# A change to a kernel

A Trainium2 kernel in raw Bass. Each change is traced through the code before it is run; then its result is given, and at the end why.

## The inputs

From the reference program:

~~~python
D_MODEL = 1024
BATCH = 1
SEQ = 512
DEPTH = 1
HEAD_DIM = 64
D_ATTN = D_MODEL // 2
D_RWKV = D_MODEL - D_ATTN
D_MIX = D_ATTN + D_RWKV
N_ATTN_HEADS = D_ATTN // HEAD_DIM
N_RWKV_HEADS = D_RWKV // HEAD_DIM
DILATED_BRANCHES = ((128, 1), (512, 4), (2048, 16))
Q_BLOCK = 128
LORA_DECAY = 32
LORA_AAA = 32
LORA_MV = 32
LORA_GATE = 96
D_FF = 4 * D_MODEL
NORM_EPS = 1e-6
GN_EPS = 64e-5
N_SHIFT = 3 * D_RWKV + LORA_DECAY + LORA_AAA + LORA_GATE
N_COLS_FIRST = 3 * D_ATTN + N_SHIFT
N_COLS_REST = N_COLS_FIRST + LORA_MV
N_ATTN_HEADS_2 = 8
ATTN_WIDTH = N_ATTN_HEADS_2 * HEAD_DIM
POOL_WIDTH = D_MODEL - ATTN_WIDTH
POOL_WINDOWS = (2, 4, 8, 16)
N_POOL_GROUPS = len(POOL_WINDOWS)
POOL_GROUP = POOL_WIDTH // N_POOL_GROUPS
IN_WIDTH = 3 * ATTN_WIDTH + POOL_WIDTH
MOBA_BLOCK = 256
MOBA_TOPK = 3
QUERY_CHUNK = 32
D_FF_2 = 4 * D_MODEL
EPS = 1e-6
_drawn_inputs = setup_inputs
def setup_inputs(seed=0):
    out = dict(first_inputs(seed))
    for name, value in second_inputs(seed + 1).items():
        if name != "x":
            out[name + "_2"] = value
    return out
def setup_inputs(seed=0):
    import zlib
    import numpy as np
    out = dict(_drawn_inputs(seed))
    spreads = {}
    factors = {'decay_up': 4.921,
     'aaa_a0': 3.62,
     'gn_w': 3.133,
     'gn_b': 8.0,
     'norm_mix_2': 7.107,
     'pool_scale_2': 21.851,
     'norm_mlp_2': 19.055,
     'norm_final_2': 7.401}
    for name, (base, spread) in spreads.items():
        noise = np.random.default_rng([zlib.crc32(name.encode()), seed]).standard_normal(out[name].shape)
        drawn = base * np.exp(spread * noise) if base else spread * noise
        out[name] = __import__('jax').numpy.asarray(drawn.astype(out[name].dtype))
    for name, factor in factors.items():
        out[name] = (out[name] * factor).astype(out[name].dtype)
    return out
~~~

## The kernel

This version passes the check below. Parts that the changes do not touch are left out, as marked.

~~~python
from contextlib import ExitStack
import numpy as np
import concourse.bass as bass
from concourse import mybir
F32 = mybir.dt.float32
F32R = mybir.dt.float32r
I32 = mybir.dt.int32
ALU = mybir.AluOpType
ACT = mybir.ActivationFunctionType
AX = mybir.AxisListType.X
P = 128
S = 512
TT = S // P
D = 1024
KT = D // P
# ... lines 16 to 24 left out
GW = 256
# ... lines 26 to 44 left out
def program(nc, a, out):
    with ExitStack() as ctx:
# ... lines 47 to 65 left out
        w_raw = sb("w_raw", [P, 2, KT, GW])
# ... lines 67 to 81 left out
        tmp = sb("tmp", [P, 4, S])
# ... lines 83 to 86 left out
        with ExitStack() as s:
            r = held(s)
            h_hi = r("h_hi", [P, KT, S], F32R)
            h_lo = r("h_lo", [P, KT, S], F32R)
# ... lines 91 to 170 left out
        block_hi = w_hi[:, :, :, :].rearrange("q s k n -> q (s k n)")
        block_lo = w_lo[:, :, :, :].rearrange("q s k n -> q (s k n)")
        S1, S2, S4 = by_rows(hn_odd[:, 0:S]), by_rows(hn_odd[:, S:2 * S]), by_rows(rstd[:, :])
# ... lines 174 to 203 left out
        sm = {n: sem(n) for n in names}
        w_in = [sem("w_in_even"), sem("w_in_odd")]
# ... lines 206 to 218 left out
        G_LORA, G_RKV, G_QK1, G_V1, G_OUT1, G_FFN1 = 0, 1, 7, 11, 13, 17
        T_LORA, T_RKV, T_QK1, T_V1, T_OUT1, T_FFN1 = 0, 2, 14, 22, 26, 34
        G_U2, G_IN2, G_OUT2, G_FFN2 = 49, 51, 57, 61
# ... lines 222 to 224 left out
        RKV = (4, 0, 8, 6, 2, 10)
        PREP_IN = (G_RKV + 3, G_RKV + 5, G_QK1 + 1, G_QK1 + 3)
        N_MIX1, N_FFN1, N_MIX2, N_FFN2 = range(4)
        S_MIX1, S_FFN1, S_MIX2, S_FFN2, S_FINAL = 0, 4, 12, 20, 24
        Q_FFN1, Q_MIX2, Q_FFN2, Q_FINAL = 0, 12, 24, 32
# ... lines 230 to 238 stand in the diff
            return (T_FFN1, T_FFN2)[b] + 16 * q + 2 * u
        def square_at(b, q, u):
            return 32 * b + 8 * q + 2 * u
        def done(g):
# ... lines 243 to 254 stand in the diff
        def region(b, q, u, n):
            tile = tile_at(b, q, u)
            return ps[:, 4 + n if u % 2 else (tile + n) % 4, 0:2 * P]
        def half_slot(b, q, u, j, n):
            return tmp[:, 2 * (u % 2) + j, 2 * P * n:2 * P * (n + 1)]
# ... lines 260 to 263 left out
        def landed(g):
            twice = (G_IN2 + n for n, (kind, p) in enumerate(IN2) if kind == "qk")
            return 16 * (g // 2 + 1 + sum(t <= g and t % 2 == g % 2 for t in twice))
# ... lines 267 to 278 left out
        def _(sp):
            def load(g, src, i=None, per=0, n=GW):
                if not (i is None and g < 2):
                    sp.wait_ge(sm["w_lo_ready"], at(g - 1, i, per))
                sp.dma_start(w_raw[:, g % 2, :, 0:n], src.rearrange("(k p) n -> p k n", p=P))\
                    .then_inc(w_in[g % 2], 16)
            def load_x(c):
                sp.dma_start(xn[:, c, :], a["x"][0, rows(c), :]).then_inc(x_in[c], 16)
            def load_gain(dst, src):
                sp.dma_start(dst, src.broadcast_to([P, D])).then_inc(sm["gain_loaded"], 16)
# ... lines 289 to 295 left out
            for name, (row, n) in PAGE.items():
                if name.startswith("mu"):
                    start = {"mu": 0, "mu_wa": 1536, "mu_ag": 1568}[name]
                    src = a["mu_shift"][0, start:start + n * P].rearrange("(k p) -> k p", p=P)
                elif name == "r_k":
                    src = a[name].rearrange("o h n -> (o h n)").rearrange("(k p) -> k p", p=P)
                else:
                    src = a[name][0].rearrange("(k p) -> k p", p=P)
                sp.dma_start(page[row:row + n, :], src).then_inc(sm["page_loaded"], 16)
# ... lines 305 to 307 left out
            for m, src, row in ((0, "decay_up", 0), (1, "aaa_up", 32), (2, "gate_up", 32)):
                lines = a[src].shape[1]
                sp.wait_ge(sm["consts_built"], 2)
                sp.dma_start(lora_up[row:row + lines, m, :], a[src][0]).then_inc(sm["lora_loaded"], 16)
            for n in range(1, 6):
                load_rkv(n)
            with sp.Fori(0, 2) as i:
                load(G_QK1, w1[:, bass.ds(i * 512, GW)], i, 2)
                load(G_QK1 + 1, w1[:, bass.ds(i * 512 + GW, GW)], i, 2)
            for c in range(2):
                load(G_V1 + c, w1[:, 1024 + c * GW:1024 + (c + 1) * GW])
            def load_ffn(g, up, down, gains):
                for q in range(4):
                    for u in range(4):
                        load(g + u, up[:, q * D + u * GW:q * D + (u + 1) * GW])
                    for c in range(4):
                        load(g + 4 + c, down[q * D:(q + 1) * D, cols_of(c)])
                        if (q, c) == (3, 1):
                            gains()
                    g += 8
            load(G_OUT1, a["w_out"][0][:, 0:GW])
            sp.wait_ge(sm["o_turned"], HP)
            for c in range(1, 4):
                load(G_OUT1 + c, a["w_out"][0][:, cols_of(c)])
                if c == 2:
                    sp.wait_ge(sm["y_ready"], NB)
                    load_gain(gpost, a["norm_mix_post"][0:1, :])
                    for t in range(TT):
                        load_x(t)
                    load_gain(gpre, a["norm_ffn_pre"][0:1, :])
            def gains_mix2():
                sp.wait_ge(sm["squared"], 4 + 2 * HT)
                load_gain(gpost, a["norm_ffn_post"][0:1, :])
                load_gain(gpre, a["norm_mix_2"][0:1, :])
            def gain_final():
                sp.wait_ge(sm["squared"], 4 + 4 * HT)
                load_gain(gpre, a["norm_final_2"].rearrange("(o d) -> o d", o=1))
            load_ffn(G_FFN1, a["w_ffn_up"][0], a["w_ffn_down"][0], gains_mix2)
            w2 = a["w_in_2"][0]
            for c in range(2):
                load(G_U2 + c, w2[:, 1536 + c * GW:1536 + (c + 1) * GW])
            for n, (kind, p) in enumerate(IN2):
                g = G_IN2 + n
                if kind == "v":
                    load(g, w2[:, 1024 + p * GW:1024 + (p + 1) * GW])
                else:
                    sp.wait_ge(sm["w_lo_ready"], g - 1)
                    for k in range(2):
                        columns = slice(k * 512 + p * P, k * 512 + (p + 1) * P)
                        sp.dma_start(w_raw[:, g % 2, :, k * P:(k + 1) * P], w2[:, columns].rearrange("(k q) n -> q k n", q=P))\
                            .then_inc(w_in[g % 2], 16)
            for n in range(4):
                g, half, columns = G_OUT2 + n, (n + 1) % 2, slice(n // 2 * 512, n // 2 * 512 + 512)
                sp.wait_ge(sm["w_lo_ready"], g - 1)
                sp.dma_start(wide(w_raw, g), a["w_out_2"][0][half * 512:(half + 1) * 512, columns].rearrange("(k q) n -> q k n", q=P))\
                    .then_inc(w_in[g % 2], 16)
            sp.wait_ge(sm["p_turned"], 8 * H)
            load_gain(gpre, a["norm_mlp_2"][0:1, :])
            load_ffn(G_FFN2, a["w_up_2"][0], a["w_down_2"][0], gain_final)
            for c in range(TT):
                sp.wait_ge(sm["out_ready"], c + 1)
                sp.dma_start(out[0, rows(c), :], xn[:, c, :]).then_inc(sm["stored"], 16)
            sp.wait_ge(sm["stored"], 16 * TT)
        @blk.tensor
        def _(pe):
            mm = nc.tensor.matmul
            def product(g, tile, banks, hb, hi, lo, first=True, last=True, i=None, per=0, tper=0, between=None,
                        lower=None):
                pe.wait_ge(sm["w_lo_ready"], at(g + 1, i, per))
                for j in range(2):
                    if first and not (i is None and tile + j < 4):
                        pe.wait_ge(sm["tile_evacuated"], at(tile + j - 3, i, tper))
                    o = ps[:, banks[j], :]
                    for k in range(KT):
                        if lower is not None and j == 0:
                            pe.wait_ge(sm["hlo_ready"], lower + k + 1)
                        whi = w_hi[:, g % 2, k, j * P:(j + 1) * P]
                        wlo = w_lo[:, g % 2, k, j * P:(j + 1) * P]
                        mm(o, whi, hi[:, hb + k, :], start=first and k == 0, stop=False)
                        mm(o, whi, lo[:, hb + k, :], start=False, stop=False)
                        m = mm(o, wlo, hi[:, hb + k, :], start=False, stop=last and k == KT - 1)
                    m.then_inc(sm["mm_done"], 1)
                    if between is not None and j == 0:
                        between()
            def product_loop(g, tile, n, between=None, lower=None):
                with pe.Fori(0, n) as i:
                    for c in range(2):
                        product(g + c, tile + 2 * c, [(tile + 2 * c + j) % 4 for j in range(2)], 0, h_hi, h_lo,
                                i=i, per=2, tper=4, between=between and (lambda: between(i, c)),
                                lower=lower if c == 0 else None)
            def product_natural(g, tile):
                for c in range(2):
                    pe.wait_ge(sm["w_lo_ready"], g + c + 1)
                    for b in range(2):
                        t = tile + 2 * c + b
                        pe.wait_ge(sm["tile_evacuated"], t - 3)
                        for q in range(2):
                            o = ps[:, t % 4, q * GW:(q + 1) * GW]
                            tok = slice((2 * b + q) * P, (2 * b + q + 1) * P)
                            for k in range(KT):
                                whi, wlo = w_hi[:, (g + c) % 2, k, :], w_lo[:, (g + c) % 2, k, :]
# ... lines 409 to 412 left out
            def row_product(o, tok, g, hb, hi, lo, first, last, own=True, ks=range(KT)):
                for k in ks:
                    whi, wlo = w_hi[:, g % 2, k, :], w_lo[:, g % 2, k, :]
# ... lines 416 to 419 left out
            def natural_group(g, tile, hb, hi, lo, first=True, last=True, i=None, per=0, tper=0):
                pe.wait_ge(sm["w_lo_ready"], at(g + 1, i, per))
                for b in range(2):
                    if first:
                        pe.wait_ge(sm["tile_evacuated"], at(tile + b - 3, i, tper))
# ... lines 425 to 428 left out
            def turn_rows(n, c):
# ... lines 430 to 432 left out
                for k in range(KT):
                    m = nc.tensor.transpose(ps[:, 4 + 2 * (c % 2) + k // 4, k % 4 * P:(k % 4 + 1) * P],
                                            hn[c % 2][:, k * P:(k + 1) * P], ident[:, :])
                    if k % 4 == 3:
                        m.then_inc(sm["rows_turned"], 1)
            def last_pair(n, g, tile, part):
                for c, late in ((0, 0), (1, 0), (0, 1), (1, 1), (2, 0), (3, 0), (2, 1), (3, 1)):
                    if c == 0:
                        pe.wait_ge(sm["w_lo_ready"], g + late + 1)
                    if not late:
                        pe.wait_ge(sm["tile_evacuated"], tile + c - 3)
# ... lines 444 to 452 left out
            def half_tokens(n, o, w, half):
                for k in range(KT):
# ... lines 455 to 457 left out
                    whi, wlo = w(w_hi, k), w(w_lo, k)
                    mm(o[:, tok], whi, h_hi[:, k, tok], start=k == 0, stop=False)
                    mm(o[:, tok], whi, h_lo[:, k, tok], start=False, stop=False)
                    m = mm(o[:, tok], wlo, h_hi[:, k, tok], start=False, stop=k == KT - 1)
                return m
            def first_tiles(n, g, tile):
                for half in range(2):
                    for c in range(2):
                        pe.wait_ge(sm["w_lo_ready"], g + c + 1)
# ... lines 467 to 469 left out
                                pe.wait_ge(sm["tile_evacuated"], t - 3)
# ... lines 471 to 476 left out
                                turn_rows(n, 3)
            H_NORM = (H_MIX1, H_FFN1, H_MIX2, H_FFN2)
            def seven_products(b, q, u):
                g, tile, n = group(b, q, u), tile_at(b, q, u), seventh(b, q, u)
                low, high = slice(0, 2 * P), slice(2 * P, 4 * P)
# ... lines 482 to 532 stand in the diff
                    pe.wait_ge(sm["w_lo_ready"], g + 1)
                    for ks in (range(0, 6), range(6, 8)):
                        pe.wait_ge(sm["squared"], squares + ks[-1] + 1)
                        for c in range(TT):
                            if c % 2 == 0 and ks[0] == 0:
                                pe.wait_ge(sm["tile_evacuated"], tile + c // 2 - 3)
# ... lines 539 to 546 left out
            def out_pair(n, g, tile):
                last_pair(n, g, tile, lambda c, late: row_product(
                    ps[:, (tile + c) % 4, late * GW:(late + 1) * GW], rows(c), g + late, 0, h_hi, h_lo, True, True))
# ... lines 550 to 554 left out
            pe.wait_ge(sm["w_lo_ready"], 1)
# ... lines 556 to 581 left out
            def bonus_sum(p):
                pe.wait_ge(sm["bonus_in"], p + 1)
                mm(ps[:, 6, :], ones64[:, :], tmp[:, 1, :], start=True, stop=True).then_inc(sm["bonus_sum"], 1)
# ... lines 585 to 595 left out
            def after(name, count):
                if count > 0:
                    pe.wait_ge(sm[name], count)
# ... lines 599 to 603 left out
            def gram(i, src, done):
                for p in range(HP):
                    for e, c in ((0, 0), (1, 1), (0, 1), (1, 0)):
                        m = mm(ps[half[c], 2 + e, p * P:(p + 1) * P], src[half[e], p, tok(i, c)], kr[half[e], p, :, tok(i, c)],
                               start=True, stop=True)
                        if p == HP - 1 and c != e:
                            m.then_inc(sm[done], 1)
# ... lines 611 to 815 left out
            pe.wait_ge(sm["tile_evacuated"], T_OUT1)
# ... lines 817 to 862 left out
                    pe.wait_ge(sm["tile_evacuated"], T_IN2 + 2 * IN2.index(("qk", p)) + 2)
# ... lines 864 to 876 left out
                    pe.wait_ge(sm["tile_evacuated"], T_IN2 + 2 * IN2.index(("v", p // 2)) + 2)
# ... lines 878 to 902 left out
            def channels(n, base):
                g, tile = G_IN2 + n, T_IN2 + 2 * n
                pe.wait_ge(sm["w_lo_ready"], g + 1)
                for j in range(2):
                    pe.wait_ge(sm["tile_evacuated"], tile + j - 3)
                    o = ps[:, (tile + j) % 4, :]
                    for k in range(KT):
                        whi, wlo = (w[:, g % 2, k, j * P:(j + 1) * P] for w in (w_hi, w_lo))
# ... lines 911 to 922 left out
                        pe.wait_ge(sm["tile_evacuated"], tile + c // 2 - 3)
# ... lines 924 to 930 left out
            def mixed_step(o, c, g, hi, lo, k, first, last):
                whi, wlo = wide(w_hi, g)[:, k, :], wide(w_lo, g)[:, k, :]
# ... lines 933 to 941 left out
            def in_and_attention():
# ... lines 943 to 952 left out
                pe.wait_ge(sm["w_lo_ready"], g + 1)
                pe.wait_ge(sm["hlo_ready"], H_OUT2 + HP)
                for c in range(TT):
                    pe.wait_ge(sm["tile_evacuated"], T_OUT2 + c - 3)
# ... lines 957 to 963 left out
                pe.wait_ge(sm["w_lo_ready"], g + 1)
# ... lines 965 to 981 left out
        def _(act):
            af = nc.scalar.activation
            def split(g, i=None, per=0, n=GW):
                act.wait_ge(w_in[g % 2], at(landed(g), i, 8 * per))
                if not (i is None and g < 2):
                    act.wait_ge(sm["mm_done"], at(done(g - 1), i, 2 * per))
                af(w_hi[:, g % 2, :, 0:n], w_raw[:, g % 2, :, 0:n], ACT.Copy).then_inc(sm["w_hi_ready"], 1)
            def evacuate(g, j, tile, dst, i=None, per=0, func=ACT.Copy, scale=1.0, bank=None):
                act.wait_ge(sm["mm_done"], at(done(g) + j + 1, i, 2 * per))
                af(dst, ps[:, tile % 4 if bank is None else bank, :], func, scale=scale).then_inc(sm["tile_evacuated"], 1)
            def part(src, c, g):
                act.drain()
                af(hn[c % 2][:, 0:src.shape[-1]], src, ACT.Square, accum_out=ssq[:, c, g:g + 1]).then_inc(sm["part_squared"], 1)
# ... lines 995 to 1005 left out
            def upper(n, c):
                for b in range(2):
                    act.wait_ge(sm["rows_turned"], 8 * n + 2 * c + b + 1)
                    af(h_hi[:, 4 * b:4 * b + 4, rows(c)], by_k(ps[:, 4 + 2 * (c % 2) + b, :]), ACT.Copy).then_inc(sm["hhi_ready"], 1)
            roots = [0]
            def split_freed(n, g):
                act.wait_ge(w_in[g % 2], landed(g))
                act.wait_ge(sm["slot_free"], n)
                af(w_hi[:, g % 2, :, :], w_raw[:, g % 2, :, :], ACT.Copy).then_inc(sm["w_hi_ready"], 1)
            def norm_pair(n, g, last, twice):
# ... lines 1016 to 1031 left out
                    second_root(n, 2)
                split(g + 1)
                if twice:
                    second_root(n, 3)
                upper(n, 2)
# ... lines 1037 to 1043 stand in the diff
                block_upper(b, q, u, A11, w_raw[:, g % 2, :, 0:P], 2).then_inc(sm["wb_hi"], 1)
# ... lines 1045 to 1053 stand in the diff
                act.wait_ge(sm["squared"], at_ + j + 1)
                af(half_slot(b, q, u, j, n), region(b, q, u, 0), ACT.Copy).then_inc(sm["u_ready"], 1)
            def rest(b, q, u):
                act.wait_ge(sm["mm_done"], done(group(b, q, u)) + A22 + 1)
                af(half_slot(b, q, u, 1, 0), region(b, q, u, 0), ACT.Relu)
# ... lines 1059 to 1076 stand in the diff
                    act.wait_ge(sm["t_sum"], 3 * b + count)
                else:
                    act.wait_ge(sm["t_pool"], 2 * b + count)
                af(th[:, (1, 0, 2, 3)[n]], src, ACT.Copy).then_inc(sm["t_hi"], 1)
            def down_upper(g, half):
                act.wait_ge(w_in[g % 2], landed(g))
                act.wait_ge(sm["mm_done"], done(g - 1) + 2 * half + 2)
                k = slice(KH * half, KH * (half + 1))
                m = af(w_hi[:, g % 2, k, :], w_raw[:, g % 2, k, :], ACT.Copy)
# ... lines 1086 to 1147 stand in the diff
                        if c < 2:
                            split(g + c + 2)
                        if c == 3:
                            upper_a(b, q + 1, 0)
                            upper_sum(b, q + 1, 0, SUM2)
                            upper_sum(b, q + 1, 0, SUM1)
                        for j in range(2):
                            if q == 3:
                                act.wait_ge(sm["tile_evacuated"], tile + 2 * c + j + 1)
                                for t in (2 * j, 2 * j + 1):
                                    part((yw, xn)[b][:, t, cols_of(c)], t, c)
                            elif q == 0 and b == 0:
                                act.wait_ge(sm["mm_done"], done(g + c) + j + 1)
                                af(yw[:, 2 * j:2 * j + 2, cols_of(c)], two(ps[:, (tile + 2 * c + j) % 4, :]), ACT.Copy)\
                                    .then_inc(sm["tile_evacuated"], 1)
# ... lines 1163 to 1171 left out
            split(G_LORA, n=160)
# ... lines 1173 to 1180 left out
            af(par[:, 0:PAGE_ROWS], ps[:, 3, 0:PAGE_ROWS], ACT.Copy).then_inc(sm["par_ready"], 1)
            for j in range(2):
                act.wait_ge(sm["mm_done"], j + 1)
                act.wait_ge(sm["consts_built"], 2)
                af(zraw[:, j, 1:S + 1], ps[:, j, :], ACT.Copy).then_inc(sm["tile_evacuated"], 1)
# ... lines 1186 to 1188 left out
            def lora(p):
# ... lines 1190 to 1192 left out
                af(gT[:, p, :], ps[:, 6, :], ACT.Copy).then_inc(sm["lora_evacuated"], 1)
            def norm_square(p):
# ... lines 1195 to 1199 left out
                af(hsq[:, 0, :], tmp[:, 0, :], ACT.Square).then_inc(sm["kk_sq"], 1)
# ... lines 1201 to 1231 left out
            def natural_v(g, tile):
                for c in range(2):
                    split(g + c + 1)
                    for b in range(2):
                        act.wait_ge(sm["mm_done"], done(g + c) + b + 1)
                        af(Vn[:, 2 * b:2 * b + 2, c * GW:(c + 1) * GW],
                           ps[:, (tile + 2 * c + b) % 4, :].rearrange("p (t n) -> p t n", t=2), ACT.Copy)\
                            .then_inc(sm["tile_evacuated"], 1)
# ... lines 1240 to 1284 left out
            def weights(m):
                n, e = m // 2, m % 2
                w = (n % TT + 1) * P
                at_ = m // 8 * 8 + e * TT + n % TT
# ... lines 1289 to 1394 left out
                        .then_inc(sm["tile_evacuated"], 1)
# ... lines 1396 to 1433 left out
                act.wait_ge(sm["tile_evacuated"], tile + c + 1)
# ... lines 1435 to 1442 left out
            act.wait_ge(sm["tile_evacuated"], T_OUT2 + 4)
# ... lines 1444 to 1447 left out
                act.wait_ge(sm["tile_evacuated"], T_OUT2 + 4 + c + 1)
# ... lines 1449 to 1452 left out
                act.wait_ge(sm["tile_evacuated"], tile + c + 1)
# ... lines 1454 to 1456 left out
        def _(dve):
            v = nc.vector
            def split(g, i=None, per=0, n=GW):
                dve.wait_ge(sm["w_hi_ready"], at(g + 1, i, per))
                v.tensor_tensor(w_lo[:, g % 2, :, 0:n], w_raw[:, g % 2, :, 0:n], w_hi[:, g % 2, :, 0:n].bitcast(F32),
                                ALU.subtract).then_inc(sm["w_lo_ready"], 1)
            def lower(h, k, src):
                dve.wait_ge(sm["hhi_ready"], h + k + 1)
                v.tensor_tensor(h_lo[:, k, :], src, h_hi[:, k, :].bitcast(F32), ALU.subtract).then_inc(sm["hlo_ready"], 1)
            def inverse(at_, count):
                dve.wait_ge(sm["sd_ready"], count)
# ... lines 1468 to 1472 left out
            def lower_rows(n, c):
                for b in range(2):
                    dve.wait_ge(sm["hhi_ready"], H_NORM[n] + 2 * c + b + 1)
                    v.tensor_tensor(h_lo[:, 4 * b:4 * b + 4, rows(c)], by_k(ps[:, 4 + 2 * (c % 2) + b, :]),
                                    h_hi[:, 4 * b:4 * b + 4, rows(c)].bitcast(F32), ALU.subtract).then_inc(sm["hlo_ready"], 1)
            H_NORM = (H_MIX1, H_FFN1, H_MIX2, H_FFN2)
            def sums_ready(count, parts):
                dve.wait_ge(sm["part_squared"], count)
# ... lines 1481 to 1483 left out
            def norm_twice(n, g, sums, last):
# ... lines 1485 to 1505 left out
                split(g + 1)
# ... lines 1507 to 1509 left out
            def norm_once(n, g, sums, last):
# ... lines 1511 to 1517 left out
                split(g)
                lower_rows(n, 0)
                lower_rows(n, 1)
                last(2)
                normed(2)
                last(3)
                normed(3)
# ... lines 1525 to 1542 stand in the diff
                if step < 3:
                    dve.wait_ge(sm["u_ready"], 3 * seventh(b, q, u) + step + 1)
                else:
                    dve.drain()
                o = half_slot(b, q, u, j, half)
                v.tensor_tensor(o, o, region(b, q, u, r), ALU.add).then_inc(sm["c_added"], 1)
            def square_low(b, q, u, j):
                at_ = square_at(b, q, u) + j
                dve.wait_ge(sm["a_ready"], at_ + 1)
                dve.wait_ge(sm["square_f32"], at_ + 1)
                v.tensor_tensor(a_lo[:, 2 * u + j, :], hsq[:, j, :], a_hi[:, 2 * u + j, :].bitcast(F32), ALU.subtract)\
                    .then_inc(sm["squared"], 1)
            def sums_t():
                def banks(k):
                    return [(slice(c * P, (c + 1) * P), by_k(ps[:, 4 + 2 * c + k, :])) for c in range(2)]
                for tok, o in banks(1):
                    m = v.tensor_tensor(tf2[:, 0, :, tok], o, h_hi[:, 0:KH, 2 * P + tok.start:2 * P + tok.stop].bitcast(F32),
                                        ALU.subtract)
                m.then_inc(sm["t_sum"], 1)
                for tok, o in banks(0):
                    v.tensor_tensor(tf1[:, 0, :, tok], o, h_hi[:, 0:KH, tok].bitcast(F32), ALU.subtract)
                dve.drain()
                v.tensor_tensor(tf1[:, 0], tf1[:, 0], h_lo[:, 0:KH, 0:2 * P].bitcast(F32), ALU.subtract).then_inc(sm["t_sum"], 1)
                dve.drain()
                for tok, o in banks(1):
                    m = v.tensor_tensor(tf1[:, 1, :, tok], o, tf1[:, 0, :, tok], ALU.subtract)
                m.then_inc(sm["t_sum"], 1)
            def lower_t(b, n):
                src, at_ = ((tf1[:, 1], 1), (tf1[:, 0], 0), (tf2[:, 0], 2), (tf2[:, 1], 3))[n]
# ... lines 1572 to 1625 stand in the diff
                    for c in range(4 if q < 3 else 2):
                        if c == 3:
                            for n in (A11, SUM2, SUM1):
                                lower_block(b, q + 1, 0, n)
# ... lines 1630 to 1632 left out
                        if c < 2:
                            split(g + c + 2)
# ... lines 1635 to 1643 left out
            split(G_LORA, n=160)
# ... lines 1645 to 1649 left out
            split(G_RKV)
# ... lines 1651 to 1701 left out
            def prep_normed(p):
# ... lines 1703 to 1707 left out
                v.tensor_tensor(tmp[:, 2, :], tmp[:, 0, :], nrm, ALU.mult).then_inc(sm["kk_ready"], 1)
            def prep_last(p):
# ... lines 1710 to 1712 left out
                v.tensor_tensor(kap[:, p, :], tmp[:, 2, :], eE, ALU.mult).then_inc(sm["prep_done"], 1)
            def shift_tile(g, j):
                tile = T_RKV + 2 * (g - G_RKV) + j
                dve.wait_ge(sm["tile_evacuated"], tile + 1)
# ... lines 1717 to 1719 left out
                dve.wait_ge(sm["tile_evacuated"], j + 1)
# ... lines 1721 to 1914 left out
            def window(g):
                dve.wait_ge(sm["tile_evacuated"], T_U2 + g + 1)
                v.tensor_copy(upad[:, 0, 16:16 + S], uT[:, g, :])
                dve.drain()
                for s in range(g + 1):
                    src, dst = upad[:, s % 2, :], upad[:, (s + 1) % 2, :]
# ... lines 1921 to 1938 left out
                    .then_inc(sm["tile_evacuated"], 1)
# ... lines 1940 to 1947 left out
                    .then_inc(sm["tile_evacuated"], 1)
# ... lines 1949 to 1959 left out
                    .then_inc(sm["tile_evacuated"], 1)
# ... lines 1961 to 1987 left out
                v.tensor_tensor(o, o, ps[:, (T_OUT2 + c) % 4, :], ALU.add).then_inc(sm["tile_evacuated"], 1)
# ... lines 1989 to 1995 left out
                v.tensor_tensor(o, o, ps[:, (T_OUT2 + 4 + c) % 4, :], ALU.add).then_inc(sm["tile_evacuated"], 1)
# ... lines 1997 to 2002 left out
                v.tensor_tensor(o, o, ps[:, (tile + c) % 4, :], ALU.add).then_inc(sm["tile_evacuated"], 1)
# ... lines 2004 to 2006 left out
        def _(pool):
# ... lines 2008 to 2066 left out
            for p in range(HP):
                pool.wait_ge(sm["cum_ready"], p + 1)
                g_.tensor_tensor(lx, tmp[:, 3, :], kap[:, p, :], ALU.subtract).then_inc(sm["lx_ready"], 1)
# ... lines 2070 to 2075 left out
                g_.tensor_tensor(bh[:, p, :], bh[:, p, :], tmp[:, 2, :], ALU.mult).then_inc(sm["prep_pool"], 1)
# ... lines 2077 to 2092 left out
            def first_inverse(i):
# ... lines 2094 to 2098 left out
                g_.tensor_tensor(Rm[i % 2][:, :, :], spread(identc[:, :]), Rm[i % 2][:, :, :], ALU.subtract).then_inc(sm["r0_ready"], 1)
# ... lines 2100 to 2136 left out
            shifted_output(NB - 2)
            shifted_output(NB - 1)
            pool.drain()
            def sums_s(b, q, u):
# ... lines 2141 to 2147 stand in the diff
                g_.tensor_tensor(raw(g, 2), raw(g, 0), raw(g, 2), ALU.subtract).then_inc(sm["s_sum"], 1)
# ... lines 2149 to 2157 stand in the diff
                x = tmp[:, 2 * (u % 2) + j, :]
                g_.tensor_tensor(hsq[:, j, :], x, x, ALU.mult).then_inc(sm["square_f32"], 1)
            def ffn(b, n):
# ... lines 2161 to 2188 stand in the diff
                            sums_s(b, q, u + 2)
                    square_f32(b, q, 3, 0)
                    square_f32(b, q, 3, 1)
            pool.nop().then_inc(sm["squared"], 4)
            ffn(0, N_FFN1)
# ... lines 2194 to 2200 left out
            pool.wait_ge(sm["tile_evacuated"], T_U2 + 1)
# ... lines 2202 to 2230 left out
~~~

## The check

Each version is built for the chip and then run in the instruction-level simulator with its race detector on. The run must end, and the outputs must be finite and agree with the reference within bounds. A version can fail by a data race, a semaphore race, a deadlock, NaN or inf, wrong values, a read of memory that it has not written, or a refusal by the build. The simulator fills memory that was never written with NaN and refuses most reads of bytes that still belong to an earlier tile.

## Change 1, to the kernel above

~~~diff
--- before.py
+++ after.py
@@ -230,9 +230,9 @@
         H_MIX1, H_OUT1, H_FFN1, H_MIX2, H_OUT2, H_FFN2 = (8 * n for n in range(6))
         A11, A12, SUM2, SUM1, SUM3, SUM4, A22 = range(7)
         def seven(q):
-            return range(2 if q == 0 else 0, 4)
+            return range(4 if q else 0)
         def seventh(b, q, u):
-            return 14 * b + (u - 2 if q == 0 else 4 * q - 2 + u)
+            return 12 * b + 4 * (q - 1) + u
         def group(b, q, u):
             return (G_FFN1, G_FFN2)[b] + 8 * q + u
         def tile_at(b, q, u):
@@ -243,12 +243,15 @@
             return 2 * g + 5 * sum(group(b, q, u) < g for b in range(2) for q in range(4) for u in seven(q))
         def block_free(b, q, u, n):
             g = group(b, q, u)
-            if u == seven(q)[0]:
+            if u == 0:
                 return done(g - 1 if n < SUM3 else g)
-            return done(g - 1) + n + 1
-        def blocks(w, n, count=1):
-            at_ = (n + 4) % 8 * S
+            return done(g - 1) + (0 if n == A22 else n + 1)
+        def blocks(w, u, n, count=1):
+            at_ = (n + (u % 2 if n == A22 else 0) + 4) % 8 * S
             return by_rows(w[:, at_:at_ + count * S])
+        def block_at(b, q, u, n):
+            order = (A11, SUM2, SUM1, SUM4, A22) if u == 0 else (A22, A11, SUM2, SUM1, SUM4)
+            return 5 * seventh(b, q, u) + order.index(n) + 1
         def raw(g, part):
             k, j = ((0, 0), (1, 0), (0, 1), (1, 1))[part]
             return w_raw[:, g % 2, KH * k:KH * (k + 1), j * P:(j + 1) * P]
@@ -482,51 +485,47 @@
                 rhs = ((h_hi[:, 0:KH, low], h_lo[:, 0:KH, low]), (h_hi[:, KH:KT, low], h_lo[:, KH:KT, low]),
                        (th[:, 1, :, :], tl[:, 1, :, :]), (th[:, 0, :, :], tl[:, 0, :, :]), (th[:, 2, :, :], tl[:, 2, :, :]),
                        (h_hi[:, KH:KT, high], h_lo[:, KH:KT, high]), (th[:, 3, :, :], tl[:, 3, :, :]))
-                after_tiles = u == seven(q)[0]
                 def one(x, r, begin):
                     hi, lo = rhs[x]
                     o = region(b, q, u, r)
                     for k in range(KH):
-                        whi, wlo = blocks(block_hi, x)[:, k, :], blocks(block_lo, x)[:, k, :]
+                        whi, wlo = blocks(block_hi, u, x)[:, k, :], blocks(block_lo, u, x)[:, k, :]
                         mm(o, whi, hi[:, k, :], start=begin and k == 0, stop=False, skip_group_check=True)
                         mm(o, whi, lo[:, k, :], start=False, stop=False, skip_group_check=True)
                         m = mm(o, wlo, hi[:, k, :], start=False, stop=k == KH - 1, skip_group_check=True)
                     m.then_inc(sm["mm_done"], 1)
                 pe.wait_ge(sm["tile_evacuated"], tile - 3)
-                pe.wait_ge(sm["wb_lo"], 5 * n + 1)
+                pe.wait_ge(sm["wb_lo"], block_at(b, q, u, A11))
                 one(A11, 0, True)
-                if after_tiles:
+                if u == 0:
                     pe.wait_ge(sm["tile_evacuated"], tile - 2)
                 one(A12, 1, True)
-                pe.wait_ge(sm["wb_lo"], 5 * n + 2)
-                if q == 0 and after_tiles:
-                    pe.wait_ge(sm["t_lo"], 4 * b + 1)
+                pe.wait_ge(sm["wb_lo"], block_at(b, q, u, SUM2))
+                if (q, u) == (1, 0):
+                    pe.wait_ge(sm["t_lo"], 4 * b + 4)
                 pe.wait_ge(sm["u_ready"], 3 * n + 1)
                 one(SUM2, 0, False)
-                pe.wait_ge(sm["wb_lo"], 5 * n + 3)
-                if q == 0 and after_tiles:
-                    pe.wait_ge(sm["t_lo"], 4 * b + 2)
-                if after_tiles:
+                pe.wait_ge(sm["wb_lo"], block_at(b, q, u, SUM1))
+                if u == 0:
                     pe.wait_ge(sm["tile_evacuated"], tile - 1)
                 one(SUM1, 2, True)
-                pe.wait_ge(sm["wb_lo"], 5 * n + 4)
-                if q == 0 and after_tiles:
-                    pe.wait_ge(sm["t_lo"], 4 * b + 3)
+                pe.wait_ge(sm["w_lo_ready"], g + 1)
                 pe.wait_ge(sm["u_ready"], 3 * n + 2)
                 one(SUM3, 0, False)
-                pe.wait_ge(sm["wb_lo"], 5 * n + 5)
-                if after_tiles:
+                pe.wait_ge(sm["wb_lo"], block_at(b, q, u, SUM4))
+                if u == 0:
                     pe.wait_ge(sm["tile_evacuated"], tile)
                 one(SUM4, 3, True)
-                pe.wait_ge(sm["w_lo_ready"], g + 1)
-                if q == 0 and after_tiles:
-                    pe.wait_ge(sm["t_lo"], 4 * b + 4)
+                pe.wait_ge(sm["wb_lo"], block_at(b, q, u, A22))
                 pe.wait_ge(sm["u_ready"], 3 * n + 3)
                 one(A22, 0, False)
             def ffn(b, n, after_norm):
                 for q in range(4):
                     if q == 0:
                         first_tiles(n, group(b, 0, 0), tile_at(b, 0, 0))
+                        for u in (2, 3):
+                            t = tile_at(b, 0, u)
+                            product(group(b, 0, u), t, [(t + j) % 4 for j in range(2)], 0, h_hi, h_lo)
                     for u in seven(q):
                         seven_products(b, q, u)
                     g, tile, squares = group(b, q, 4), tile_at(b, q, 4), 4 + square_at(b, q, 0)
@@ -1037,7 +1036,7 @@
                 upper(n, 3)
             def block_upper(b, q, u, n, src, count=1):
                 act.wait_ge(sm["mm_done"], block_free(b, q, u, n + count - 1))
-                return af(blocks(block_hi, n, count), src, ACT.Copy)
+                return af(blocks(block_hi, u, n, count), src, ACT.Copy)
             def upper_a(b, q, u):
                 g = group(b, q, u)
                 act.wait_ge(w_in[g % 2], landed(g))
@@ -1045,9 +1044,11 @@
             def upper_sum(b, q, u, n):
                 act.wait_ge(sm["s_sum"], 4 * seventh(b, q, u) + {SUM1: 1, SUM2: 2, SUM3: 3, SUM4: 4}[n])
                 src = {SUM1: S1, SUM2: S2, SUM3: raw(group(b, q, u), 2), SUM4: S4}[n]
-                block_upper(b, q, u, n, src).then_inc(sm["wb_hi"], 1)
+                block_upper(b, q, u, n, src).then_inc(sm["w_hi_ready" if n == SUM3 else "wb_hi"], 1)
             def upper_a22(b, q, u):
-                block_upper(b, q, u, A22, raw(group(b, q, u), 3)).then_inc(sm["w_hi_ready"], 1)
+                g = group(b, q, u)
+                act.wait_ge(w_in[g % 2], landed(g))
+                block_upper(b, q, u, A22, raw(g, 3)).then_inc(sm["wb_hi"], 1)
             def copied(b, q, u, step):
                 at_, (product, j, n) = square_at(b, q, u), ((A11, 0, 0), (SUM2, 0, 1), (SUM3, 1, 1))[step]
                 act.wait_ge(sm["mm_done"], done(group(b, q, u)) + product + 1)
@@ -1059,18 +1060,16 @@
             def positive(b, q, u, j):
                 if j == 0:
                     act.wait_ge(sm["c_added"], 4 * seventh(b, q, u) + 4)
-                    af(tmp[:, 2 * (u % 2), :], tmp[:, 2 * (u % 2), :], ACT.Relu).then_inc(sm["tile_evacuated"], 1)
+                    o = tmp[:, 2 * (u % 2), :]
                 else:
                     o = half_slot(b, q, u, 1, 1)
-                    af(o, o, ACT.Relu).then_inc(sm["tile_evacuated"], 1)
-            def square(u, j):
+                af(o, o, ACT.Relu).then_inc(sm["tile_evacuated"], 1)
+            def square_high(u, j):
+                act.drain()
                 af(a_hi[:, 2 * u + j, :], tmp[:, 2 * (u % 2) + j, :], ACT.Square).then_inc(sm["a_ready"], 1)
             def first_up(b, u, j):
-                at_ = square_at(b, 0, u) + j
-                act.wait_ge(sm["squared"], at_ + 1)
-                evacuate(group(b, 0, u), j, tile_at(b, 0, u) + j, tmp[:, 2 * u + j, :], func=ACT.Relu)
-                act.drain()
-                square(u, j)
+                act.wait_ge(sm["squared"], square_at(b, 0, u) + j + 1)
+                evacuate(group(b, 0, u), j, tile_at(b, 0, u) + j, tmp[:, 2 * (u % 2) + j, :], func=ACT.Relu)
             def upper_t(b, n):
                 src, count = ((tf1[:, 1], 3), (tf1[:, 0], 2), (tf2[:, 0], 1), (tf2[:, 1], 2))[n]
                 if n < 2:
@@ -1086,62 +1085,64 @@
                 if half:
                     m.then_inc(sm["w_hi_ready"], 1)
             def up(b, q, u):
-                first = u == seven(q)[0]
-                if first:
+                if u == 0:
                     upper_sum(b, q, u, SUM3)
                 else:
-                    upper_a22(b, q, u)
                     rest(b, q, u - 1)
+                    if u < 3:
+                        upper_a22(b, q, u + 1)
                 copied(b, q, u, 0)
-                if first:
+                if u == 0:
                     upper_sum(b, q, u, SUM4)
                     upper_a22(b, q, u)
-                else:
-                    positive(b, q, u - 1, 0)
-                    act.drain()
-                    square(u - 1, 0)
                 if u < 3:
                     upper_a(b, q, u + 1)
                 else:
                     down_upper(group(b, q, 4), 0)
                 copied(b, q, u, 1)
+                if u == 0:
+                    upper_a22(b, q, u + 1)
                 if u < 3:
                     upper_sum(b, q, u + 1, SUM2)
-                if first and q == 0:
-                    upper_t(b, 3)
-                if not first:
-                    positive(b, q, u - 1, 1)
+                if u:
+                    positive(b, q, u - 1, 0)
                 if u < 3:
                     upper_sum(b, q, u + 1, SUM1)
                 else:
                     down_upper(group(b, q, 4), 1)
-                if not first:
-                    act.drain()
-                    square(u - 1, 1)
+                if u:
+                    positive(b, q, u - 1, 1)
                 copied(b, q, u, 2)
+                if u:
+                    square_high(u - 1, 0)
                 if u < 3:
                     upper_sum(b, q, u + 1, SUM3)
                     upper_sum(b, q, u + 1, SUM4)
+                if u:
+                    square_high(u - 1, 1)
             def ffn(b):
-                first_up(b, 0, 0)
-                upper_t(b, 0)
-                upper_t(b, 1)
-                first_up(b, 0, 1)
-                upper_a(b, 0, 2)
-                upper_sum(b, 0, 2, SUM2)
-                upper_sum(b, 0, 2, SUM1)
-                upper_t(b, 2)
-                first_up(b, 1, 0)
-                first_up(b, 1, 1)
+                for u in range(4):
+                    if u:
+                        split(group(b, 0, u + 1))
+                    for j in range(2):
+                        first_up(b, u, j)
+                        if u == 1:
+                            upper_t(b, j)
+                        if u == 2:
+                            upper_t(b, 2 + j)
+                            if j:
+                                act.wait_ge(sm["t_lo"], 4 * b + 4)
+                        if u or j:
+                            square_high(u - 1 + j, 1 - j)
                 for q in range(4):
                     for u in seven(q):
                         up(b, q, u)
-                    rest(b, q, 3)
-                    positive(b, q, 3, 0)
-                    positive(b, q, 3, 1)
-                    act.drain()
-                    square(3, 0)
-                    square(3, 1)
+                    if q:
+                        rest(b, q, 3)
+                        positive(b, q, 3, 0)
+                        positive(b, q, 3, 1)
+                        square_high(3, 0)
+                    square_high(3, 1)
                     g, tile = group(b, q, 4), tile_at(b, q, 4)
                     split(g + 1)
                     for c in range(4 if q < 3 else 2):
@@ -1525,18 +1526,17 @@
                 split(g + 1)
                 lower_rows(n, 2)
                 lower_rows(n, 3)
-            def block_lower(n, src, count=1):
-                return v.tensor_tensor(blocks(block_lo, n, count), src, blocks(block_hi, n, count).bitcast(F32), ALU.subtract)
+            def block_lower(u, n, src, count=1):
+                return v.tensor_tensor(blocks(block_lo, u, n, count), src, blocks(block_hi, u, n, count).bitcast(F32), ALU.subtract)
             def lower_block(b, q, u, n):
-                g, at_ = group(b, q, u), 5 * seventh(b, q, u)
-                if n == A22:
+                g = group(b, q, u)
+                src = {A11: w_raw[:, g % 2, :, 0:P], SUM1: S1, SUM2: S2, SUM3: raw(g, 2), SUM4: S4, A22: raw(g, 3)}[n]
+                if n == SUM3:
                     dve.wait_ge(sm["w_hi_ready"], g + 1)
-                    block_lower(n, raw(g, 3)).then_inc(sm["w_lo_ready"], 1)
-                    return
-                order = (A11, SUM2, SUM1, SUM3, SUM4)
-                dve.wait_ge(sm["wb_hi"], at_ + order.index(n) + 1)
-                src = {A11: w_raw[:, g % 2, :, 0:P], SUM1: S1, SUM2: S2, SUM3: raw(g, 2), SUM4: S4}[n]
-                block_lower(n, src, 2 if n == A11 else 1).then_inc(sm["wb_lo"], 1)
+                    block_lower(u, n, src).then_inc(sm["w_lo_ready"], 1)
+                else:
+                    dve.wait_ge(sm["wb_hi"], block_at(b, q, u, n))
+                    block_lower(u, n, src, 2 if n == A11 else 1).then_inc(sm["wb_lo"], 1)
             def added(b, q, u, step):
                 n, j, half, r = ((A12, 0, 0, 1), (SUM1, 0, 1, 2), (SUM3, 1, 1, 2), (SUM4, 0, 1, 3))[step]
                 dve.wait_ge(sm["mm_done"], done(group(b, q, u)) + n + 1)
@@ -1572,54 +1572,54 @@
                 dve.wait_ge(sm["t_hi"], 4 * b + n + 1)
                 v.tensor_tensor(tl[:, at_], src, th[:, at_].bitcast(F32), ALU.subtract).then_inc(sm["t_lo"], 1)
             def up(b, q, u):
-                first = u == seven(q)[0]
-                if first:
+                if u == 0:
                     lower_block(b, q, u, SUM3)
                     lower_block(b, q, u, SUM4)
-                else:
                     lower_block(b, q, u, A22)
+                elif u < 3:
+                    lower_block(b, q, u + 1, A22)
                 added(b, q, u, 0)
-                if first:
-                    lower_block(b, q, u, A22)
-                else:
-                    square_low(b, q, u - 1, 0)
+                if u == 0:
+                    lower_block(b, q, u + 1, A22)
                 if u < 3:
                     lower_block(b, q, u + 1, A11)
                     lower_block(b, q, u + 1, SUM2)
                 added(b, q, u, 1)
-                if first and q == 0:
-                    lower_t(b, 3)
                 if u < 3:
                     lower_block(b, q, u + 1, SUM1)
+                added(b, q, u, 2)
+                if u < 3:
+                    lower_block(b, q, u + 1, SUM3)
                 else:
                     split(group(b, q, 4))
-                added(b, q, u, 2)
-                if not first:
-                    square_low(b, q, u - 1, 1)
-                if u < 3:
-                    lower_block(b, q, u + 1, SUM3)
+                if u:
+                    square_low(b, q, u - 1, 0)
                 added(b, q, u, 3)
                 if u < 3:
                     lower_block(b, q, u + 1, SUM4)
+                if u:
+                    square_low(b, q, u - 1, 1)
             def add_rows(dst, tile, g, j, columns):
                 dve.wait_ge(sm["mm_done"], done(g) + j + 1)
                 o = dst[:, 2 * j:2 * j + 2, columns]
                 v.tensor_tensor(o, o, two(ps[:, (tile + j) % 4, :]), ALU.add).then_inc(sm["tile_evacuated"], 1)
             def ffn(b):
                 sums_t()
-                lower_t(b, 0)
-                lower_t(b, 1)
-                for n in (A11, SUM2, SUM1):
-                    lower_block(b, 0, 2, n)
-                square_low(b, 0, 0, 0)
-                square_low(b, 0, 0, 1)
-                lower_t(b, 2)
-                square_low(b, 0, 1, 0)
-                square_low(b, 0, 1, 1)
+                for u in range(4):
+                    if u:
+                        split(group(b, 0, u + 1))
+                    for j in range(2):
+                        if u == 1:
+                            lower_t(b, j)
+                        if u == 2:
+                            lower_t(b, 2 + j)
+                        if u or j:
+                            square_low(b, 0, u - 1 + j, 1 - j)
                 for q in range(4):
                     for u in seven(q):
                         up(b, q, u)
-                    square_low(b, q, 3, 0)
+                    if q:
+                        square_low(b, q, 3, 0)
                     square_low(b, q, 3, 1)
                     g, tile = group(b, q, 4), tile_at(b, q, 4)
                     split(g + 1)
@@ -2141,7 +2141,7 @@
                 g, n = group(b, q, u), seventh(b, q, u)
                 pool.wait_ge(w_in[g % 2], landed(g))
                 if n:
-                    pool.wait_ge(sm["wb_lo"], 5 * n - 2)
+                    pool.wait_ge(sm["wb_lo"], block_at(*before(b, q, u), SUM1))
                 g_.tensor_tensor(S1, raw(g, 2), raw(g, 3), ALU.add).then_inc(sm["s_sum"], 1)
                 pool.drain()
                 g_.tensor_tensor(S2, S1, raw(g, 0), ALU.subtract).then_inc(sm["s_sum"], 1)
@@ -2149,9 +2149,13 @@
             def last_sum(b, q, u):
                 g, n = group(b, q, u), seventh(b, q, u)
                 if n:
-                    pool.wait_ge(sm["wb_lo"], 5 * n)
+                    pool.wait_ge(sm["wb_lo"], block_at(*before(b, q, u), SUM4))
                 pool.drain()
                 g_.tensor_tensor(S4, raw(g, 1), S2, ALU.subtract).then_inc(sm["s_sum"], 1)
+            def before(b, q, u):
+                if u:
+                    return b, q, u - 1
+                return (b, q - 1, 3) if q > 1 else (b - 1, 3, 3)
             def square_f32(b, q, u, j):
                 pool.wait_ge(sm["tile_evacuated"], tile_at(b, q, u) + j + 1)
                 pool.wait_ge(sm["squared"], square_at(b, q, u) + j + 3)
@@ -2161,28 +2165,23 @@
                 pool.wait_ge(sm["t_sum"], 3 * b + 1)
                 t3, t4 = tf2[:, 0], tf2[:, 1]
                 g_.tensor_tensor(t3, t3, h_lo[:, 0:KH, 2 * P:4 * P].bitcast(F32), ALU.subtract).then_inc(sm["t_pool"], 1)
-                pool.wait_ge(sm["rows_turned"], 8 * n + 8)
-                sums_s(b, 0, 2)
-                last_sum(b, 0, 2)
                 square_f32(b, 0, 0, 0)
-                square_f32(b, 0, 0, 1)
                 pool.wait_ge(sm["t_sum"], 3 * b + 3)
                 g_.tensor_tensor(t4, h_hi[:, KH:KT, 0:2 * P].bitcast(F32), tf1[:, 1], ALU.subtract)
                 pool.drain()
                 g_.tensor_tensor(t4, t4, h_lo[:, KH:KT, 0:2 * P].bitcast(F32), ALU.add).then_inc(sm["t_pool"], 1)
-                square_f32(b, 0, 1, 0)
-                square_f32(b, 0, 1, 1)
-                for q in range(4):
-                    if q:
-                        sums_s(b, q, 0)
-                        last_sum(b, q, 0)
-                    for u in seven(q):
-                        first = u == seven(q)[0]
-                        if first:
-                            sums_s(b, q, u + 1)
+                square_f32(b, 0, 0, 1)
+                for u in range(1, 4):
+                    square_f32(b, 0, u, 0)
+                    square_f32(b, 0, u, 1)
+                for q in range(1, 4):
+                    sums_s(b, q, 0)
+                    last_sum(b, q, 0)
+                    sums_s(b, q, 1)
+                    for u in range(4):
                         if u < 3:
                             last_sum(b, q, u + 1)
-                        if not first:
+                        if u:
                             square_f32(b, q, u - 1, 0)
                             square_f32(b, q, u - 1, 1)
                         if u < 2:
~~~

### Trace

1. Hunks in order.
- `seven`, `seventh`: q=0 loses its seven-product groups; numbering is 12 per block.
- `block_free`, `blocks`, `block_at`: A22 alternates between two 512-column blocks; new counts for `wb_hi`/`wb_lo`.
- PE `seven_products`, `ffn`: waits on `wb_lo`, `w_lo_ready`, `t_lo`; q=0 u=2,3 become `product`.
- ACT `block_upper`, `upper_sum`, `upper_a22`, `positive`, `square_high`, `first_up`, `up`, `ffn`: SUM3 now increments `w_hi_ready`, A22 increments `wb_hi`; calls reordered.
- DVE `block_lower`, `lower_block`, `up`, `ffn`: the same swap for `w_lo_ready`/`wb_lo`; calls reordered.
- Pool `sums_s`, `last_sum`, `before`, `ffn`: waits through `block_at`; the `rows_turned` wait and the q=0 sums go.

2. Numbering. `seven(0)` is `range(0)` and `seven(1..3)` is `range(4)`. `seventh(0,1,0)=0`, `seventh(0,3,3)=11`, `seventh(1,1,0)=12`: contiguous. `done(g)` adds 5 per seven-product group, so a group of 7 products is counted as 2+5. Consistent.

3. Blocks. `at_ = (n + (u % 2 if n == A22 else 0) + 4) % 8 * S` gives A11/A12 blocks 4,5; SUM2 6; SUM1 7; SUM3 0; SUM4 1; A22 2 for even u, 3 for odd u. Blocks 0..3 are slot 0 and 4..7 slot 1. For b=0, q=1, u=0, g=25; the preceding down group 24 used slot 0 and 23 used slot 1. `done(g - 1 if n < SUM3 else g)` therefore waits for 23 for blocks 4..7 and for 24 for blocks 0..2. For u=1, A22 needs `done(25)`, so group 24 is over before block 3 is written. For u=2 block 2 waits `done(26)`, when group 25 is over. Reuse by PE is covered.

4. Down group 29 (odd, slot 1). Half 0 writes blocks 4,5 after `done(28)+2` (A12 of u=3), half 1 writes 6,7 after `done(28)+4` (SUM1). That fits.

5. q=0. Could ACT and DVE block each other? `first_up` for u=2, j=0 needs `squared >= 5`; the initial 4 plus `square_low(b,0,0,0)` supply it, which DVE issues at u=0, j=1. ACT's wait for `t_lo >= 4*b+4` follows `upper_t(b,3)`, and DVE reaches `lower_t(b,3)` after `square_low(b,0,1,1)`, whose `square_high` ACT has already issued. Pool's `square_f32(b,0,0,0)` needs `squared >= 3`, given. No cycle shows. Aliases of `tf1`, `tf2`, `th` and `a_hi` are in left-out lines.

6. The removed `rows_turned` wait. The next Pool use of S1/S2 in the block is `sums_s(b,1,0)`, gated by `w_in` at `landed(25)`; SP's load of 25 waits `w_lo_ready >= 24`, reached after most of q=0. The row transposes of the norm precede that, so the removal is closed by `sp.wait_ge(sm["w_lo_ready"], at(g - 1, i, per))`.

7. Order of `wb_hi` increments by ACT against `block_at`. For b=0, q=1: u=0 is n=0, order `(A11, SUM2, SUM1, SUM4, A22)`, counts 1..5. A11, SUM2, SUM1 are issued before, at c==3 of q=0: 1,2,3. In `up(b,1,0)` ACT issues SUM3 (`w_hi_ready`), `copied` step 0, SUM4 (4), `upper_a22(b,q,0)` (5). Then `upper_a(b, q, u + 1)` issues A11 of u=1, count 6. Then `copied(b, q, u, 1)`. Only then `if u == 0: upper_a22(b, q, u + 1)`, count 7, and SUM2 of u=1, count 8.

8. What does `block_at` say for u=1? Order `(A22, A11, SUM2, SUM1, SUM4)`: A22 is 5*1+0+1 = 6 and A11 is 7. ACT's real order at this place is A11=6, A22=7. The two are swapped. For u=2, ACT in `up(b,q,1)` issues `upper_a22(b, q, u + 1)` before `copied(…,0)` and `upper_a`, so A22=11, A11=12, matching. u=3 matches as well. Only u=1 is swapped.

9. Consequence on DVE. In `up(b,1,0)`: lower SUM3, SUM4, A22 of u=0, `added(…,0)`, then `if u == 0: lower_block(b, q, u + 1, A22)`. It executes `dve.wait_ge(sm["wb_hi"], 6)`, met by the increment of A11(1). It then reads `blocks(block_hi, 1, A22)`, block 3 of `w_hi`, and writes block 3 of `w_lo`. ACT's write of block 3 comes after `copied(b,q,0,1)`, which waits for product SUM2 on PE.

10. Could any other wait hold DVE back? `added(…,0)` waits for `done(25)+A12+1` and `u_ready` 1; A12 precedes SUM2 on PE. Neither lies behind ACT's A22(1). So DVE reads block 3 of `w_hi` with nothing ordering it against ACT's write; the old content is the down group's upper part, so the bytes are written ones. The engines run in parallel and, by the Trainium skill's overview page, order only through semaphores. The difference stored in `w_lo` would also be wrong for u=1. The same happens for q=2, q=3 and b=1.

11. The second swap: `w_lo_ready` now follows SUM3. For u=0, `lower_block(SUM3)` raises it to g+1=26. SP's load of group 27 waits `w_lo_ready >= 26` and writes `w_raw[:, 1, …]`, the slot of group 25. ACT's `upper_a22(b,1,0)` reads `raw(25, 3)` after SUM4, and DVE's `lower_block(A22)` later still. Is there a wait between them? SP's stream holds only that one, so the DMA may overwrite `raw(25,3)` while it is read. Before the change the increment sat on the A22 lowering, last reader of that slot for u=0. A second unordered pair.

12. The rest of that slot for u≥1: A22 is lowered before SUM3 there, but Pool's `last_sum` reading `raw(g,1)` is ordered only with SUM4 (`s_sum` count 4), not SUM3 (count 3). A possible further overlap.

13. Deadlock from the swap? DVE's `lower_block(…,1,A11)` waits for 7, reached once `copied(…,1)` passes, which needs PE's SUM2(0) with `wb_lo >= 2` and `u_ready`: available. PE's A22(0) needs `wb_lo` 5, issued. No hang.

14. Weighing. Step 9 holds on every schedule: the wait value 6 names A22 but A11 raises it, so the read of `w_hi` block 3 is unordered with ACT's write. Step 11 is a second race in the same part. Wrong values would follow, but the race detector should speak first; `wb_hi` is raised by ACT alone in queue order, so a semaphore race is less likely. The forecast is a data race.

Verdict before the run: it fails with a data race (chance of passing: 3 in 100).

### Result

The version failed with a data race.

~~~text
RaceCondition: Single-core race (core 0)
WRITE(w_raw) without proper synchronization with prior op READ(w_raw) which is Activation instruction #323, but this WRITE is only synchronized with Activation instructions through #320. The current op is SDMA packets on HWDGE queue of SP (qSPDynamicHW) engines 0,1,2,3,4,5,6,7,8,9,10,11,12,13,14,15 (#53 on engine 0).
Prior Instruction I-11685 : ACT Activation wait:S[mm_done]>=50 out=[dt.float32r@w_hi_set+1024:[[4096, 128], [1, 512]]] in=[dt.float32@w_raw_set+3200:[[4096, 128], [256, 4], [1, 128]], 0, 1, 0] func=ActivationFunctionType.Copy  update:S[wb_hi]++1
Current Instruction I-153 :  SP DMACopy wait:S[w_lo_ready]>=26 out=[dt.float32@w_raw_set+2048:[[4096, 128], [256, 8], [1, 256]]] in=[dt.float32@w_ffn_up_dram_set+1536:[[4096, 128], [524288, 8], [1, 256]]] queue=qSPDynamicHW mode=Copy oob_is_err=True cce_op=AluOpType.bypass single_packet=False ant_dge_precooked=True  update:S[w_in_odd]+=16
~~~

## Trying a fix

Step 11: load 27 waits `w_lo_ready` >= 26 and overwrites `raw(25, 3)`, offset 3200, which ACT #323 reads at `mm_done` >= 50. Steps 12 and 8 show the sibling faults. `SUM4`, as last lowering everywhere, must release the slot; ACT must raise A22(1) before A11(1).

~~~diff
--- before.py
+++ after.py
@@ -251,5 +251,5 @@
             return by_rows(w[:, at_:at_ + count * S])
         def block_at(b, q, u, n):
-            order = (A11, SUM2, SUM1, SUM4, A22) if u == 0 else (A22, A11, SUM2, SUM1, SUM4)
+            order = (A11, SUM2, SUM1, SUM3, A22) if u == 0 else (A22, A11, SUM2, SUM1, SUM3)
             return 5 * seventh(b, q, u) + order.index(n) + 1
         def raw(g, part):
@@ -510,8 +510,8 @@
                     pe.wait_ge(sm["tile_evacuated"], tile - 1)
                 one(SUM1, 2, True)
-                pe.wait_ge(sm["w_lo_ready"], g + 1)
+                pe.wait_ge(sm["wb_lo"], block_at(b, q, u, SUM3))
                 pe.wait_ge(sm["u_ready"], 3 * n + 2)
                 one(SUM3, 0, False)
-                pe.wait_ge(sm["wb_lo"], block_at(b, q, u, SUM4))
+                pe.wait_ge(sm["w_lo_ready"], g + 1)
                 if u == 0:
                     pe.wait_ge(sm["tile_evacuated"], tile)
@@ -1045,5 +1045,5 @@
                 act.wait_ge(sm["s_sum"], 4 * seventh(b, q, u) + {SUM1: 1, SUM2: 2, SUM3: 3, SUM4: 4}[n])
                 src = {SUM1: S1, SUM2: S2, SUM3: raw(group(b, q, u), 2), SUM4: S4}[n]
-                block_upper(b, q, u, n, src).then_inc(sm["w_hi_ready" if n == SUM3 else "wb_hi"], 1)
+                block_upper(b, q, u, n, src).then_inc(sm["w_hi_ready" if n == SUM4 else "wb_hi"], 1)
             def upper_a22(b, q, u):
                 g = group(b, q, u)
@@ -1094,6 +1094,7 @@
                 copied(b, q, u, 0)
                 if u == 0:
+                    upper_a22(b, q, u)
                     upper_sum(b, q, u, SUM4)
-                    upper_a22(b, q, u)
+                    upper_a22(b, q, u + 1)
                 if u < 3:
                     upper_a(b, q, u + 1)
@@ -1101,6 +1102,4 @@
                     down_upper(group(b, q, 4), 0)
                 copied(b, q, u, 1)
-                if u == 0:
-                    upper_a22(b, q, u + 1)
                 if u < 3:
                     upper_sum(b, q, u + 1, SUM2)
@@ -1532,5 +1531,5 @@
                 g = group(b, q, u)
                 src = {A11: w_raw[:, g % 2, :, 0:P], SUM1: S1, SUM2: S2, SUM3: raw(g, 2), SUM4: S4, A22: raw(g, 3)}[n]
-                if n == SUM3:
+                if n == SUM4:
                     dve.wait_ge(sm["w_hi_ready"], g + 1)
                     block_lower(u, n, src).then_inc(sm["w_lo_ready"], 1)
@@ -1575,6 +1574,6 @@
                 if u == 0:
                     lower_block(b, q, u, SUM3)
+                    lower_block(b, q, u, A22)
                     lower_block(b, q, u, SUM4)
-                    lower_block(b, q, u, A22)
                 elif u < 3:
                     lower_block(b, q, u + 1, A22)
@@ -2150,5 +2149,5 @@
                 g, n = group(b, q, u), seventh(b, q, u)
                 if n:
-                    pool.wait_ge(sm["wb_lo"], block_at(*before(b, q, u), SUM4))
+                    pool.wait_ge(sm["w_lo_ready"], group(*before(b, q, u)) + 1)
                 pool.drain()
                 g_.tensor_tensor(S4, raw(g, 1), S2, ALU.subtract).then_inc(sm["s_sum"], 1)
~~~

All readers of a `w_raw` slot, Pool's `last_sum` included, now precede the `SUM4` lowering that releases it. ACT and DVE both count 1 to 5 per group in the order of `block_at`, and every wait names an increment that arrives without a cycle. What remains is hidden behind the first fault: the earlier q=0 squares against left-out aliases of `tf1` and `tf2`, and the dropped `rows_turned` wait. Both look ordered, so a pass is likelier than not. Chance of passing: 80 in 100.

The patched version passed the check.

The run confirms that the patched version passes; it was not run on a chip. The patch cures: every read of a slot precedes the `SUM4` lowering that now frees it. It gives up the release at SUM3: for u=0 the lowerings of A22 and SUM4 now stand between SUM3's and the release, and for u=1 to 3 that of SUM4 does. The swap could also be mended by changing `block_at` and DVE's order for u=1. No hunk was tested alone. The forecast's "Both look ordered" partly guesses at left-out lines.

## Why change 1 failed

The rule from the code: the load of group g may overwrite its slot once `sp.wait_ge(sm["w_lo_ready"], at(g - 1, i, per))` passes, so every reader of group g - 2 must be ordered before that increment. Before the change A22's lowering, which came after SUM4's, raised it.

The second rule: a count names an increment only if ACT issues its increments in the order that `block_at` assumes; for u=1 it did not.

A chip can be harmed: the Trainium skill's architecture page calls unsynchronised access to the same memory a real hazard, and A22 may read group 27's weights.

The trace in hindsight. Step 11 decided it. Step 14 led with another pair, from step 9, and called this one "a second race in the same part"; the reported race is step 11's.

Step 8's swap, on which step 9 rests, stands in the code, but the report does not show it, and no run tested it alone. The patched version removes it by placing `upper_a22(b, q, u + 1)` before `upper_a`. Step 12's overlap with Pool is real in the printed lines too, and the patched version closes it: DVE's lowering of SUM4 follows ACT's, which waits for the fourth `s_sum` of the group. Step 5 left aliases to left-out lines.

To carry over. When a semaphore that frees a buffer for the next DMA is moved to another instruction, list every reader of that buffer on each engine and check that each is ordered before the new increment, or before the DMA by another wait. When count positions are computed from an order tuple, compare them with the order in which the engine really issues the increments.
